# A change to a kernel

A Trainium2 kernel in Tile. Each change is traced through the code before it is run; then its result is given, and at the end why.

## The inputs

From the reference program:

~~~python
D_MODEL = 1024
BATCH = 1
SEQ = 512
DEPTH = 1
N_META = 16
D_FF = 2816
D_CONV = 512
CONV_WIDTH = 31
D_SSM = 512
SSM_GROUP = 16
N_SSM_GROUPS = D_SSM // SSM_GROUP
SSM_STATE = 64
N_BRANCHES = 2
D_IN = 2 * D_CONV + D_SSM + N_BRANCHES * D_MODEL
DT_MIN = 1e-3
DT_MAX = 1e-1
EPS = 1e-6
kernel_name = "hybrid_meta_conformer_conv_s5_gated_macaron"
~~~

The reference program's inputs, by name, type and shape:

~~~text
x: float32 [1, 512, 1024]
meta_tokens: float32 [16, 1024]
ffn1_norm: float32 [1, 1024]
ffn1_w1: float32 [1, 1024, 2816]
ffn1_w3: float32 [1, 1024, 2816]
ffn1_w2: float32 [1, 2816, 1024]
mix_norm: float32 [1, 1024]
w_in: float32 [1, 1024, 3584]
b_gate: float32 [1, 2048]
conv_dw: float32 [1, 31, 512]
conv_dw_b: float32 [1, 512]
conv_ln_g: float32 [1, 512]
conv_ln_b: float32 [1, 512]
conv_proj: float32 [1, 512, 1024]
ssm_lam_re: float32 [1, 32, 64]
ssm_lam_im: float32 [1, 32, 64]
ssm_log_dt: float32 [1, 32]
ssm_b_re: float32 [1, 32, 64, 16]
ssm_b_im: float32 [1, 32, 64, 16]
ssm_c_re: float32 [1, 32, 16, 64]
ssm_c_im: float32 [1, 32, 16, 64]
ssm_d: float32 [1, 512]
ssm_w_v: float32 [1, 512, 1024]
ssm_w_g: float32 [1, 512, 1024]
w_out: float32 [1, 1024, 1024]
ffn2_norm: float32 [1, 1024]
ffn2_w1: float32 [1, 1024, 2816]
ffn2_w3: float32 [1, 1024, 2816]
ffn2_w2: float32 [1, 2816, 1024]
final_norm: float32 [1024]
~~~

## The kernel

This version passes the check below. Parts that the changes do not touch are left out, as marked.

~~~python
import math
from contextlib import ExitStack
import concourse.bass as bass
import concourse.tile as tile
from concourse import mybir
from concourse.masks import make_identity
from concourse._compat import with_exitstack
F32 = mybir.dt.float32
F32R = mybir.dt.float32r
I32 = mybir.dt.int32
AF = mybir.ActivationFunctionType
ALU = mybir.AluOpType
P = 128
NMETA = 16
S = 512
L = S + NMETA
D = 1024
KD = D // P
FF = 2816
DC = 512
KC = DC // P
CW = 31
G = 32
H = 16
T = 8
C = L // T
CM = NMETA // T
CX = C - CM
HALF = L // 2
EPS = 1e-6
MAGIC = float(1.5 * 2 ** 23)
@with_exitstack
def tile_hybrid_block(
    ctx: ExitStack, tc: tile.TileContext,
    x, meta_tokens, ffn1_norm, ffn1_w1, ffn1_w3, ffn1_w2, mix_norm, w_in, b_gate,
    conv_dw, conv_dw_b, conv_ln_g, conv_ln_b, conv_proj,
    lam_re, lam_im, log_dt, b_re, b_im, c_re, c_im, d_skip, w_v, w_g, w_out,
    ffn2_norm, ffn2_w1, ffn2_w3, ffn2_w2, final_norm, out,
):
    nc = tc.nc
    x, out = x[0], out[0]
    (ffn1_norm, ffn1_w1, ffn1_w3, ffn1_w2, mix_norm, w_in, b_gate, conv_dw, conv_dw_b,
     conv_ln_g, conv_ln_b, conv_proj, lam_re, lam_im, log_dt, b_re, b_im, c_re, c_im, d_skip,
     w_v, w_g, w_out, ffn2_norm, ffn2_w1, ffn2_w3, ffn2_w2) = (
        a[0] for a in (ffn1_norm, ffn1_w1, ffn1_w3, ffn1_w2, mix_norm, w_in, b_gate, conv_dw,
                       conv_dw_b, conv_ln_g, conv_ln_b, conv_proj, lam_re, lam_im, log_dt,
                       b_re, b_im, c_re, c_im, d_skip, w_v, w_g, w_out, ffn2_norm, ffn2_w1,
                       ffn2_w3, ffn2_w2))
    V, A, PL = nc.vector, nc.scalar, nc.gpsimd
    cst = ctx.enter_context(tc.tile_pool(name="cst", bufs=1))
    hp = ctx.enter_context(tc.tile_pool(name="hp", bufs=9))
    op = ctx.enter_context(tc.tile_pool(name="op", bufs=1))
    rawp = ctx.enter_context(tc.tile_pool(name="rawp", bufs=4))
    wsp = ctx.enter_context(tc.tile_pool(name="wsp", bufs=7))
    tp = ctx.enter_context(tc.tile_pool(name="tp", bufs=2))
    rp = ctx.enter_context(tc.tile_pool(name="rp", bufs=2))
    psp = ctx.enter_context(tc.tile_pool(name="psp", bufs=6, space=bass.MemoryType.PSUM))
    psm = ctx.enter_context(tc.tile_pool(name="psm", bufs=2, space=bass.MemoryType.PSUM))
    seq = [0]
    def nm(s):
        seq[0] += 1
        return f"{s}_{seq[0]}"
    def one():
        return psp.tile([P, 512], F32, tag="pp", name=nm("pp"))
    def two():
        return [one()[:, :HALF], one()[:, :HALF]]
    def bank():
        return psm.tile([P, 512], F32, tag="pm", name=nm("pm"))
    def tmp():
        return tp.tile([P, L], F32, tag="t", name=nm("t"), bufs=4)
    def tmp2(tag="m", bufs=2):
        return tp.tile([P, L], F32, tag=tag, name=nm(tag), bufs=bufs)
    ident = cst.tile([P, P], F32, name="ident")
    make_identity(nc, ident)
    ones = cst.tile([P, P], F32, name="ones")
    V.memset(ones, 1.0)
    mhalf = cst.tile([P, 1], F32, name="mhalf")
    V.memset(mhalf, -0.5)
    def cols(ap, n, name):
        t = cst.tile([P, n], F32, name=name)
        A.dma_start(t, ap.rearrange("(k p) -> p k", p=P))
        return t
    h = [hp.tile([P, T, C], F32, tag="h", name=f"h{k}") for k in range(KD)]
    hv = [t.rearrange("p t c -> p (t c)") for t in h]
    xh = [op.tile([P, L], F32R, tag=f"xh{k}", name=f"xh{k}") for k in range(KD)]
    xl = [op.tile([P, L], F32R, tag=f"xl{k}", name=f"xl{k}") for k in range(KD)]
    def nat(ap):
        return ap.rearrange("p (c t) -> p t c", t=T)
    def halves(n):
        return [slice(j * HALF, (j + 1) * HALF) for j in range(2)] if n == L else [slice(0, n)]
    def split(hi, lo, src):
        A.copy(hi, src)
        V.tensor_tensor(lo, src, hi.bitcast(F32), op=ALU.subtract)
    def load_w(ap, nk, ncol=P):
        raw = rawp.tile([P, 8 * P], F32, tag="raw", name=nm("raw"))
        n = nk * ncol
        nc.sync.dma_start(raw[:, :n].rearrange("p (k c) -> p k c", k=nk),
                          ap.rearrange("(k p) c -> p k c", p=P))
        hi = wsp.tile([P, 8 * P], F32R, tag="w", name=nm("whi"))
        lo = wsp.tile([P, 8 * P], F32R, tag="w", name=nm("wlo"))
        split(hi[:, :n], lo[:, :n], raw[:, :n])
        return (hi[:, :n].rearrange("p (k c) -> p k c", k=nk),
                lo[:, :n].rearrange("p (k c) -> p k c", k=nk))
    def mm3(outs, w, mov, nk, off=0):
        wh, wl = w
        for k in range(nk):
            for j, (a, lo) in enumerate(((wh, 0), (wl, 0), (wh, 1))):
                for n, o in enumerate(outs):
                    nc.tensor.matmul(o, a[:, k, off:off + P], mov(k, n, lo),
                                     start=(k == 0 and j == 0), stop=(k == nk - 1 and j == 2))
    def operand(k, src, gcol, n):
        dh, dl = xh[k][:, :n], xl[k][:, :n]
        A.activation(dh, src, AF.Copy, scale=gcol)
        V.scalar_tensor_tensor(dl, src, gcol, dh.bitcast(F32), op0=ALU.mult, op1=ALU.subtract)
    class SumSq:
        def __init__(self, n):
            self.n, self.acc = n, None
        def add(self, src, eng=None):
            n = self.n
            sq = tmp2("sqa", 1) if self.acc is None else tmp2("sq")
            A.activation(sq[:, :n], src, AF.Square)
            if self.acc is None:
                self.acc = sq
            else:
                (eng or PL).tensor_tensor(self.acc[:, :n], self.acc[:, :n], sq[:, :n], op=ALU.add)
        def rstd(self, n_mean):
            n = self.n
            nb = -(-n // P)
            ps = bank()
            rc = cst.tile([P, 2, 8], F32, tag="rc", name=nm("rc"), bufs=2)
            if n % P:
                V.memset(rc[:, 0, nb - 1:nb], 1.0)
            for b in range(nb):
                w = min(P, n - b * P)
                nc.tensor.matmul(ps[:w, b:b + 1], self.acc[:, b * P:b * P + w], ones[:, 0:1],
                                 start=True, stop=True)
            nf, w = n // P, n % P
            V.tensor_scalar(rc[:, 0, :nf], ps[:, :nf], 1.0 / n_mean, EPS, op0=ALU.mult, op1=ALU.add)
            if w:
                V.tensor_scalar(rc[:w, 0, nf:nb], ps[:w, nf:nb], 1.0 / n_mean, EPS,
                                op0=ALU.mult, op1=ALU.add)
            PL.tensor_tensor(rc[:, 1, :nb], rc[:, 0, :nb], mhalf.to_broadcast([P, nb]), op=ALU.pow)
            r = rp.tile([P, L], F32, tag="r", name=nm("r"))
            for b in range(nb):
                w = min(P, n - b * P)
                if b % 4 == 0:
                    ps = bank()
                nc.tensor.matmul(ps[:, (b % 4) * P:(b % 4) * P + w],
                                 rc[:w, 1, b:b + 1].to_broadcast([w, P]), ident[:w, :w],
                                 start=True, stop=True)
                if b % 4 == 3 or b == nb - 1:
                    lo = b // 4 * 512
                    m = b * P + w - lo
                    V.tensor_copy(r[:, lo:lo + m], ps[:, :m])
            return r
    def mov528(k, n, lo):
        return (xl if lo else xh)[k][:, n * HALF:(n + 1) * HALF]
    def mov512(k, n, lo):
        return (xl if lo else xh)[k][:, :S]
    def movx(k, n, lo):
        return (xl if lo else xh)[k].rearrange("p (t c) -> p t c", t=T)[:, :, CM:]
    def ffn_up(w1, w3, f, r, n, take, pre=None):
        cs = slice(f * P, (f + 1) * P)
        mov = mov528 if n == L else mov512
        t1, t2 = tmp()[:, :n], tmp()[:, :n]
        for t, w, i in ((t1, w1, 0), (t2, w3, 1)):
            wt = pre[i] if pre else load_w(w[:, cs], KD)
            ps = two() if n == L else [one()]
            mm3(ps, wt, mov, KD)
            for p, sl in zip(ps, halves(n)):
                V.tensor_tensor(t[:, sl], p, r[:, sl], op=ALU.mult)
            if i == 0:
                A.activation(t1, t1, AF.Silu)
        take(t2, t1)
    class Strassen:
        def __init__(self, st, n2):
            self.n2 = n2
            self.sring = st.enter_context(tc.tile_pool(name=nm("sring"), bufs=3))
            self.pring = st.enter_context(tc.tile_pool(name=nm("pring"), bufs=1))
        def moving(self, xa, xb, put):
            n0, n1 = slice(0, self.n2), slice(self.n2, 2 * self.n2)
            ta, tb = tmp2("sq")[:, :2 * self.n2], tmp2("sq")[:, :2 * self.n2]
            t1, t2, t3, t4 = ta[:, n0], ta[:, n1], tb[:, n0], tb[:, n1]
            PL.tensor_tensor(t1, xa[:, n1], xa[:, n0], op=ALU.subtract)
            PL.tensor_tensor(t2, xb[:, n1], t1, op=ALU.subtract)
            PL.tensor_tensor(t3, xb[:, n1], xa[:, n1], op=ALU.subtract)
            PL.tensor_tensor(t4, xb[:, n0], t2, op=ALU.subtract)
            for name, t in (("11", xa[:, n0]), ("21", xb[:, n0]), ("22", xb[:, n1]),
                            ("t1", t1), ("t2", t2), ("t3", t3), ("t4", t4)):
                put(name, t)
        def stationary(self, views, kc):
            raw = []
            for v in views:
                t = rawp.tile([P, 8 * P], F32, tag="raw", name=nm("raw"))
# ... lines 195 to 199 left out
            s1, s2, s3, s4 = (self.sring.tile([P, KC * P], F32, tag="s", name=nm("s"))
# ... lines 201 to 206 left out
        def product(self, a, b, name, kc):
            t = wsp.tile([P, 8 * P], F32R, tag="w", name=nm("wp"))
            t = t[:, :2 * kc * P].rearrange("p (j k c) -> p j k c", j=2, k=kc)
            split(t[:, 0], t[:, 1], a[name])
            ps = one()[:, :self.n2]
            def run(ks=range(kc)):
                for k in ks:
                    for j, (c, lo) in enumerate(((0, 0), (1, 0), (0, 1))):
                        nc.tensor.matmul(ps, t[:, c, k, :], b[name](k, lo),
                                         start=(k == 0 and j == 0), stop=(k == kc - 1 and j == 2))
                return ps
            return run
        def parts(self):
            return (self.pring.tile([P, self.n2], F32, tag=t, name=nm(t))
                    for t in ("p1", "p5", "u2", "u3"))
        def up(self, w1, w3, f, b, take):
            n2 = self.n2
            cs = slice(f * P, (f + 2) * P)
            n0, n1 = slice(0, n2), slice(n2, 2 * n2)
            act = None
            for w in (w1, w3):
                a = self.stationary([w[k * DC:(k + 1) * DC, cs].rearrange("(k p) c -> p k c", p=P)
                                     for k in range(2)], KC)
                def run(name):
                    return self.product(a, b, name, KC)()
                c0, c1 = tmp()[:, :2 * n2], tmp()[:, :2 * n2]
                p1, p5, u2, u3 = self.parts()
                c00, c01, c10, c11 = c0[:, n0], c0[:, n1], c1[:, n0], c1[:, n1]
                A.copy(p1, run("11"))
                A.copy(p5, run("t1"))
                V.tensor_tensor(c00, run("21"), p1, op=ALU.add)
                V.tensor_tensor(u2, run("t2"), p1, op=ALU.add)
                V.tensor_tensor(u3, run("t3"), u2, op=ALU.add)
                PL.tensor_tensor(c11, p5, u3, op=ALU.add)
                PL.tensor_tensor(p5, p5, u2, op=ALU.add)
                V.tensor_tensor(c10, run("t4"), u3, op=ALU.add)
                V.tensor_tensor(c01, run("22"), p5, op=ALU.add)
                if act is None:
                    A.activation(c1, c1, AF.Silu)
                    A.activation(c0, c0, AF.Silu)
                    act = c0, c1
            take(c0, act[0])
            take(c1, act[1])
        def down(self, w2, f0, nf, b, d, ho, first, eng=None):
            n2, kc = self.n2, nf // 2
            v = w2[f0 * P:(f0 + nf) * P, d * P:(d + 2) * P].rearrange(
                "(k j p) c -> j p k c", j=2, p=P)
            a = self.stationary([v[0], v[1]], kc)
            n0, n1 = slice(0, n2), slice(n2, 2 * n2)
            h00, h01, h10, h11 = ho[0][:, n0], ho[0][:, n1], ho[1][:, n0], ho[1][:, n1]
            p1, p5, u2, u3 = self.parts()
            early = {}
            if first:
                for name in ("11", "21", "t1", "t2", "t3", "22"):
                    early[name] = self.product(a, b, name, kc)
                    early[name](range(kc - 1))
            def run(name):
                if name in early:
                    return early[name](range(kc - 1, kc))
                return self.product(a, b, name, kc)()
            def add(eng, o, x):
                eng.tensor_tensor(o, x, o, op=ALU.add)
            A.copy(p1, run("11"))
            add(PL, h00, p1)
            add(V, h00, run("21"))
            A.copy(p5, run("t1"))
            V.tensor_tensor(u2, run("t2"), p1, op=ALU.add)
            eng = eng or PL
            add(eng, p5, u2)
            add(PL, h01, p5)
            ps = run("t3")
            V.tensor_tensor(u3, ps, u2, op=ALU.add)
            add(eng, h11, p5)
            add(V, h11, ps)
            add(V, h01, run("22"))
            add(V, h10, run("t4"))
            add(PL, h10, u3)
    def operands(fast, kk, src, gain, r, b):
        n = 2 * fast.n2
        xs = []
        for k in (kk, kk + KC):
            t = tmp2()[:, :n]
            V.scalar_tensor_tensor(t, src[k], gain[:, k:k + 1], r[:, :n], op0=ALU.mult, op1=ALU.mult)
            xs.append(t)
        fast.moving(*xs, lambda name, t: split(b[name](kk, 0), b[name](kk, 1), t))
    class Hidden:
        def __init__(self, slot, n, fast=None):
            self.slot, self.n, self.fast = slot, n, fast
            self.hl = []
            self.b = {}
            self.held = None
        def take(self, c, g):
            V.tensor_tensor(c, c, g, op=ALU.mult)
            self.hl.append([self.slot()[:, :self.n] for _ in range(2)])
            split(*self.hl[-1], c)
        def take_half(self, c, g):
            V.scalar_tensor_tensor(c, c, 0.5, g, op0=ALU.mult, op1=ALU.mult)
            if self.held is None:
                self.held = c
                return
            pair, self.held = (self.held, c), None
            self.fast.moving(*pair, self.put)
        def put(self, name, t):
            o = self.slot()[:, :self.n].rearrange("p (c n) -> p c n", c=2)
            split(o[:, 0], o[:, 1], t)
            self.b.setdefault(name, []).append(o)
        def moving(self):
            return {name: lambda k, lo, o=o: o[k][:, lo] for name, o in self.b.items()}
    GH = G * H
    kd = tc.dram_tile([H, G * (2 * T - 1) * H], F32, name="kd")
    kdv = kd.rearrange("h (g l k) -> h g l k", g=G, l=2 * T - 1)
    td = tc.dram_tile([P, G * P], F32, name="td")
    bd = tc.dram_tile([P, G * P], F32, name="bd")
    cd = tc.dram_tile([P, T * GH], F32, name="cd")
    ud = tc.dram_tile([DC, L], F32, name="ud")
    yd = tc.dram_tile([DC, S], F32, name="yd")
    ucol = cst.tile([P, 2, G], F32, name="ucol")
    r8 = cst.tile([P, G], F32, name="r8")
    def prepare_ssm(prep):
        sm = {}
        def small(name):
            if name not in sm:
                sm[name] = prep.tile([P, G], F32, tag="s_" + name, name="s_" + name)
            return sm[name]
        def big(tag, name):
            return prep.tile([P, GH], F32, tag=tag, name=name)
        def g3d(t):
            return t.rearrange("p (g h) -> p g h", g=G)
        sgn = small("sgn")
        V.memset(sgn[:64, 0:1], 1.0)
        V.memset(sgn[64:, 0:1], -1.0)
        sg = sgn[:, 0:1]
        nat = prep.tile([G, 3, P], F32, name="nat")
        for j in range(2):
            cs = slice(j * 64, (j + 1) * 64)
            A.dma_start(nat[:, 0, cs], lam_re)
            A.dma_start(nat[:, 1, cs], lam_im)
        ldt = prep.tile([G, 1], F32, name="ldt")
        A.dma_start(ldt, log_dt.rearrange("(g o) -> g o", o=1))
        V.memset(nat[:, 2, :], 0.0)
        V.tensor_scalar(nat[:, 2, :], nat[:, 2, :], ldt, None, op0=ALU.add)
        ps = one()
        for j in range(3):
            nc.tensor.transpose(ps[:, j * G:(j + 1) * G], nat[:, j, :], ident[:G, :G])
        lr, li, ld = small("lr"), small("li"), small("ld")
        for j, t in enumerate((lr, li, ld)):
            V.tensor_copy(t, ps[:, j * G:(j + 1) * G])
        def ts(o, i, a, op0, b=None, op1=None):
            if op1 is None:
                V.tensor_scalar(o, i, a, None, op0=op0)
            else:
                V.tensor_scalar(o, i, a, b, op0=op0, op1=op1)
        def tt(o, a, b, op):
            V.tensor_tensor(o, a, b, op=op)
        def stt(o, a, s, b, op0, op1):
            V.scalar_tensor_tensor(o, a, s, b, op0=op0, op1=op1)
        mul, add, sub = ALU.mult, ALU.add, ALU.subtract
        nn, rr, pw = small("nn"), small("rr"), small("pw")
        ii = prep.tile([P, G], I32, name="ii")
        def exp_parts(y, em):
            ts(y, y, -87.0, ALU.max, 88.0, ALU.min)
            ts(nn, y, 1.4426950408889634, mul, MAGIC, add)
            ts(nn, nn, MAGIC, sub)
            stt(rr, nn, -0.693359375, y, mul, add)
            stt(rr, nn, 2.12194440e-4, rr, mul, add)
            cf = [1.0 / math.factorial(k) for k in range(8, 0, -1)]
            ts(em, rr, cf[0], mul)
            for c in cf[1:]:
                stt(em, em, c, rr, add, mul)
            ts(ii, nn, 127.0, add, float(2 ** 23), mul)
            V.tensor_copy(pw, ii.bitcast(F32))
        dt, ex, em, th = small("dt"), small("ex"), small("em"), small("th")
        e1 = small("e1")
        exp_parts(ld, e1)
        stt(dt, e1, 1.0, pw, add, mul)
        xx = small("xx")
        tt(xx, lr, dt, mul)
        tt(th, li, dt, mul)
# ... lines 385 to 387 left out
        stt(em, pw, -1.0, em, add, add)
        ts(nn, th, 1.0 / (2 * math.pi), mul, MAGIC, add)
        ts(nn, nn, MAGIC, sub)
        stt(th, nn, -6.28125, th, mul, add)
        stt(th, nn, -1.9350051879882812e-3, th, mul, add)
        stt(th, nn, -3.0199159819567e-7, th, mul, add)
        ts(th, th, 0.5, mul)
        ts(th, th, -1.6, ALU.max, 1.6, ALU.min)
        v2, sn, cn = small("v2"), small("sn"), small("cn")
        tt(v2, th, th, mul)
        sf = [(-1) ** k / math.factorial(2 * k + 1) for k in range(7, 0, -1)]
# ... lines 399 to 406 left out
        ts(cn, cn, 1.0, add)
        cm, sy, cy = small("cm"), small("sy"), small("cy")
        tt(cm, sn, sn, mul)
        ts(cm, cm, -2.0, mul)
        stt(sy, sn, 2.0, cn, mul, mul)
        ts(cy, cm, 1.0, add)
        pr = [None] + [small(f"ar{l}") for l in range(1, T + 1)]
        pi = [None] + [small(f"ai{l}") for l in range(1, T + 1)]
        tt(pr[1], ex, cy, mul)
        tt(pi[1], ex, sy, mul)
        nr, den, fr, fi, q = small("nr"), small("den"), small("fr"), small("fi"), small("q")
        tt(nr, em, cy, mul)
        tt(nr, nr, cm, add)
        tt(den, lr, lr, mul)
        tt(q, li, li, mul)
        tt(den, den, q, add)
        V.reciprocal(den, den)
        tt(fr, nr, lr, mul)
        tt(q, pi[1], li, mul)
        tt(fr, fr, q, add)
        tt(fr, fr, den, mul)
        tt(fi, pi[1], lr, mul)
        tt(q, nr, li, mul)
        tt(fi, fi, q, sub)
        tt(fi, fi, den, mul)
        def cmul(o_r, o_i, a_r, a_i, b_r, b_i):
            tt(o_r, a_r, b_r, mul)
            tt(q, a_i, b_i, mul)
            tt(o_i, a_r, b_i, mul)
            tt(den, a_i, b_r, mul)
            tt(o_r, o_r, q, sub)
            tt(o_i, o_i, den, add)
        for l in range(2, T + 1):
            cmul(pr[l], pi[l], pr[l // 2], pi[l // 2], pr[l - l // 2], pi[l - l // 2])
        tt(r8, ex, ex, mul)
        tt(r8, r8, r8, mul)
        tt(r8, r8, r8, mul)
        ts(sy, sy, sg, mul)
        tr, ti = small("nr"), small("fr2")
        cmul(tr, ti, cy, sy, cy, sy)
        cmul(cy, sy, tr, ti, tr, ti)
        cmul(ucol[:, 0, :], ucol[:, 1, :], cy, sy, cy, sy)
        yield
        def bc(t):
            return t.unsqueeze(2).to_broadcast([P, G, H])
        pb1, pb2 = big("b1", "pb1"), big("b2", "pb2")
        bre, bim = b_re.rearrange("g p h -> p g h"), b_im.rearrange("g p h -> p g h")
        A.dma_start(g3d(pb1)[:64], bre)
        A.dma_start(g3d(pb1)[64:], bim)
        A.dma_start(g3d(pb2)[:64], bim)
        A.dma_start(g3d(pb2)[64:], bre)
        ts(pb2[:64], pb2[:64], -1.0, mul)
        t1, t2 = big("b3", "bt1"), big("b4", "bt2")
        p1, p2 = big("b5", "p1"), big("b6", "p2")
        def lin(o, s1, m1, s2, m2, op, t, eng=PL, g=slice(0, G)):
            o = (o if len(o.shape) == 3 else g3d(o))[:, g]
            eng.tensor_tensor(g3d(t)[:, g], bc(s2)[:, g], g3d(m2)[:, g], op=mul)
            eng.tensor_tensor(o, bc(s1)[:, g], g3d(m1)[:, g], op=mul)
            eng.tensor_tensor(o, o, g3d(t)[:, g], op=op)
        lin(p1, fr, pb1, fi, pb2, add, t1)
        lin(p2, fr, pb2, fi, pb1, sub, t2)
        xm = prep.tile([P, G, T, H], F32, tag="q16", name="xm")
        xg = xm.rearrange("p g l h -> p g (l h)")
        V.tensor_copy(xm[:, :, 0, :], g3d(p1))
        for l in range(1, T):
            lin(xm[:, :, l, :], pr[l], p1, pi[l], p2, add, (t1, t2)[l % 2])
        yield
        cn1, cn2 = big("b1", "cn1"), big("b2", "cn2")
        n1, n2 = (t.rearrange("p (j q) -> p j q", j=4) for t in (cn1, cn2))
        cre, cim = (a.rearrange("(j g) h p -> (g h) j p", j=4) for a in (c_re, c_im))
        A.dma_start(n1[:, :, :64], cre)
        A.dma_start(n1[:, :, 64:], cim)
        A.dma_start(n2[:, :, :64], cim)
        A.dma_start(n2[:, :, 64:], cre)
        pc1, pc2 = bank(), bank()
        for j in range(4):
            nc.tensor.transpose(pc1[:, j * P:(j + 1) * P], n1[:, j, :], ident)
            nc.tensor.transpose(pc2[:, j * P:(j + 1) * P], n2[:, j, :], ident)
        q1, q2 = big("b7", "q1"), big("b8", "q2")
        V.tensor_scalar(q1, pc1, sg, None, op0=mul)
        V.tensor_scalar(q2, pc2, -1.0, None, op0=mul)
        yield
        d0, dk = small("d0"), big("b1", "dk")
        V.memset(d0, 0.0)
        A.dma_start(d0[:H, :], d_skip.rearrange("(g h) -> h g", h=H))
        PL.tensor_tensor(g3d(dk), bc(d0), ident[:, :H].unsqueeze(1).to_broadcast([P, G, H]), op=mul)
        iq = []
        for j in range(2):
            t = prep.tile([P, 3, P + H], F32, name=f"iq{j}")
            PL.tensor_copy(t[:, :, :P], ident.unsqueeze(1).to_broadcast([P, 3, P]))
            iq.append(t)
        for g0 in range(0, G, 3):
            n = min(3, G - g0)
            ps = bank()[:, :3 * (P + H)].rearrange("p (g q) -> p g q", g=3)
            t = iq[g0 // 3 % 2]
            PL.tensor_copy(t[:, :n, P:], g3d(q1)[:, g0:g0 + n, :])
            for g in range(n):
                nc.tensor.matmul(ps[:, g, :], xg[:, g0 + g, :], t[:, g, :], start=True, stop=True)
            V.tensor_tensor(g3d(dk)[:, g0:g0 + n, :], ps[:, :n, P:], g3d(dk)[:, g0:g0 + n, :],
                            op=add)
            stg = big(("b5", "b6")[g0 // 3 % 2], nm("bst"))[:, :n * P]
            A.copy(stg.rearrange("p (g q) -> p g q", g=n), ps[:, :n, :P])
            A.dma_start(bd[:, g0 * P:(g0 + n) * P], stg)
        zero = big("b2", "zero")
        PL.memset(zero, 0.0)
        for l in range(T - 1):
            nc.sync.dma_start(kdv[:, :, l, :], g3d(zero)[:H])
        for l in range(T):
            nc.sync.dma_start(kdv[:, :, T - 1 + l, :], g3d(dk)[l * H:(l + 1) * H])
        for l in range(T):
            nc.sync.dma_start(td[l * H:(l + 1) * H].rearrange("h (g k) -> h g k", g=G),
                        kdv[:, :, l:l + T, :].rearrange("h g l k -> h g (l k)"))
        cm_ = prep.tile([P, G, T, H], F32, tag="q16", name="cmat")
        ct = [(t1, PL), (big("b5", "ct3"), V), (t2, PL)]
        for j in range(2):
            g = slice(j * G // 2, (j + 1) * G // 2)
            for l in range(T):
                t, eng = ct[l % 3]
                lin(cm_[:, :, l, :], pr[l + 1], q1, pi[l + 1], q2, add, t, eng, g)
            nc.sync.dma_start(cd[:, j * 2048:(j + 1) * 2048], cm_[:, g].rearrange("p g l h -> p (g l h)"))
        yield
    with ExitStack() as st:
        hid = st.enter_context(tc.tile_pool(name="hid1", bufs=21))
        pst = st.enter_context(ExitStack())
        prep = pst.enter_context(tc.tile_pool(name="prep", bufs=1))
        g1 = cols(ffn1_norm, KD, "g1")
        mt = rawp.tile([P, 8 * P], F32, tag="raw", name="mt")[:NMETA, :]
        A.dma_start(mt, meta_tokens)
        A.activation(tmp()[:, :1], mhalf, AF.Silu)
        xta = prep.tile([P, 4, D], F32, tag="q16", name="xta")
        up = []
        for hf, w in ((0, ffn1_w1), (1, ffn1_w3)):
            cs = slice(hf * 512, (hf + 1) * 512)
            for k in range(4):
                nc.sync.dma_start(xta[:, k, cs], x[k * P:(k + 1) * P, cs])
            up.append(load_w(w[:, :P], KD))
        ss = SumSq(L)
        for k in range(KD):
            ps, pm = one(), one()
            ds = slice(k * P, (k + 1) * P)
            for q in range(4):
                nc.tensor.transpose(ps[:, q * P:(q + 1) * P], xta[:, q, ds], ident)
            nc.tensor.transpose(pm[:, :NMETA], mt[:, ds], ident[:NMETA, :NMETA])
            cp = V.tensor_copy if k % 2 == 0 else A.copy
            cp(h[k][:, :, CM:], nat(ps))
            cp(h[k][:, :, :CM].rearrange("p t c -> p c t"),
               pm[:, :NMETA].rearrange("p (c t) -> p c t", t=T))
            operand(k, hv[k], g1[:, k:k + 1], L)
        g2 = cols(mix_norm, KD, "g2")
        g3 = cols(ffn2_norm, KD, "g3")
        bg = cols(b_gate, 2 * KD, "bg")
        dwb = cols(conv_dw_b, KC, "dwb")
        lng = cols(conv_ln_g, KC, "lng")
        lnb = cols(conv_ln_b, KC, "lnb")
        dwn = prep.tile([P, DC], F32, tag="b8", name="dwn")[:CW, :]
        A.dma_start(dwn, conv_dw)
        dwt = cst.tile([P, KC, CW], F32, name="dwt")
        ps = bank()
        for i in range(KC):
            nc.tensor.transpose(ps[:, i * CW:(i + 1) * CW], dwn[:, i * P:(i + 1) * P],
                                ident[:CW, :CW])
        V.tensor_copy(dwt.rearrange("p k w -> p (k w)"), ps[:, :KC * CW])
        for k in range(KD):
            ss.add(hv[k])
        r = ss.rstd(D)
        ssm_steps = prepare_ssm(prep)
        ssn = SumSq(L)
        def slot():
            return hid.tile([P, L], F32R, tag="hd", name=nm("hd"))
        def down(f0, nf, hd, k):
            w = load_w(ffn1_w2[f0 * P:(f0 + nf) * P, k * P:(k + 1) * P], nf)
            ps = two()
            mm3(ps, w, lambda q, n, lo: hd.hl[q][lo][:, n * HALF:(n + 1) * HALF], nf)
            for p, sl in zip(ps, halves(L)):
                V.scalar_tensor_tensor(hv[k][:, sl], p, 0.5, hv[k][:, sl],
                                       op0=ALU.mult, op1=ALU.add)
        hd = Hidden(slot, L)
        for f in range(8):
            ffn_up(ffn1_w1, ffn1_w3, f, r, L, hd.take, up if f == 0 else None)
            if f < 4:
                next(ssm_steps)
        pst.close()
        sop = st.enter_context(tc.tile_pool(name="sop", bufs=1))
        sums = {t: [sop.tile([P, KC, HALF], F32R, name=f"q{t}{c}") for c in "hl"]
                for t in ("t4", "t1", "t2", "t3")}
        bx = {t: lambda kk, c, o=o: o[c][:, kk, :] for t, o in sums.items()}
        for t, k0, n in (("11", 0, 0), ("21", KC, 0), ("22", KC, 1)):
            bx[t] = lambda kk, c, k0=k0, n=n: mov528(k0 + kk, n, c)
        fast = Strassen(st, HALF)
        for k in range(KD):
            if k < KC:
                operands(fast, k, hv, g1, r, bx)
            down(0, 8, hd, k)
        hd = Hidden(slot, L)
        fast.up(ffn1_w1, ffn1_w3, 8, bx, hd.take)
        for f0 in (10, 16):
            hs = Hidden(slot, L, fast)
            for f in range(f0, f0 + 6, 2):
                fast.up(ffn1_w1, ffn1_w3, f, bx, hs.take_half)
                if f == 10:
                    for k in range(KD):
                        down(8, 2, hd, k)
            for k in range(0, KD, 2):
                fast.down(ffn1_w2, f0, 6, hs.moving(), k, hv[k:k + 2], k == 0,
                          V if f0 == 16 else PL)
                if f0 == 16:
                    for d in (k, k + 1):
                        operand(d, hv[d], g2[:, d:d + 1], L)
                        ssn.add(hv[d])
        r = ssn.rstd(D)
    with ExitStack() as st:
        mx = st.enter_context(tc.tile_pool(name="mx", bufs=1))
        sp = st.enter_context(tc.tile_pool(name="sp", bufs=2))
        rx = r.rearrange("p (t c) -> p t c", t=T)[:, :, CM:]
        def win(col):
            return load_w(w_in[:, col * P:(col + 1) * P], KD)
        def t8(ap):
            return ap.rearrange("p (t c) -> p t c", t=T)
        def proj(col):
            w = win(col)
            ps = two()
            mm3(ps, w, mov528, KD)
            return ps
        def scaled(dst, ps):
            for p, sl in zip(ps, halves(L)):
                V.tensor_tensor(dst[:, sl], p, r[:, sl], op=ALU.mult)
        sa, sz, ub = {}, {}, {}
        et = []
        def ssm_tables(i):
            e = mx.tile([P, 2, 8, C], F32, tag=f"e{i}", name=f"e{i}")
            cur = sp.tile([P, 2, 8], F32, tag="cur", name=nm("cur"), bufs=1)
# ... lines 638 to 642 left out
            while m < C:
                n = min(m, C - m)
                w = tmp2("sq")
                w2 = w[:, :8 * n].rearrange("p (g c) -> p g c", g=8)
                def cb(j):
                    return cur[:, j, :].unsqueeze(2).to_broadcast([P, 8, n])
                PL.tensor_tensor(ec[:, :, m:m + n], ec[:, :, :n], cb(0), op=ALU.mult)
                PL.tensor_tensor(w2, es[:, :, :n], cb(1), op=ALU.mult)
# ... lines 651 to 655 left out
                if m < C:
                    w3 = sp.tile([P, 16], F32, tag="tw3", name=nm("tw3"), bufs=1).rearrange("p (a g) -> p a g", a=2)
# ... lines 658 to 660 left out
                    PL.tensor_tensor(cur[:, 0], cur[:, 0], w3[:, 0], op=ALU.subtract)
                    PL.tensor_scalar(cur[:, 1], w3[:, 1], 2.0, None, op0=ALU.mult)
            et.append(e)
        def ssm_in(i):
            ps = proj(8 + i)
            u = tmp2()
            scaled(u, ps)
            nc.sync.dma_start(ud[i * P:(i + 1) * P, :], u)
            ut = sp.tile([P, 8, C], F32, tag="u", name=nm("u"), bufs=4)
            for lag in range(T):
                t = T - 1 - lag
                nc.sync.dma_start(ut[lag * H:(lag + 1) * H],
                            ud[i * P:(i + 1) * P, t * C:(t + 1) * C]
                            .rearrange("(g h) c -> h g c", h=H))
            ub[i] = ut
        def swap(dst, src):
            A.dma_start(dst[:64], src[64:])
            A.dma_start(dst[64:], src[:64])
        def f2(t):
            return t.rearrange("p g c -> p (g c)")
        def smat(name):
            return sp.tile([P, 4 * P], F32, tag="smat", name=nm(name), bufs=3)
        def ssm_state(i):
            pb = [bank(), bank()]
            for j in range(2):
                g0 = i * 8 + j * 4
                bm = smat("bm")
                nc.sync.dma_start(bm, bd[:, g0 * P:(g0 + 4) * P])
                for g in range(4):
                    nc.tensor.matmul(pb[j][:, g * C:(g + 1) * C], bm[:, g * P:(g + 1) * P],
                                     ub[i][:, j * 4 + g, :], start=True, stop=True)
            a = sp.tile([P, 8, C], F32, tag="a", name=nm("a"))
            b = sp.tile([P, 8, C], F32, tag="b", name=nm("b"))
            ec, es = et[i][:, 0], et[i][:, 1]
            for j in range(2):
                A.copy(f2(a)[:, j * HALF:(j + 1) * HALF], pb[j][:, :HALF])
            swap(b, a)
            PL.tensor_tensor(a, a, ec, op=ALU.mult)
            V.tensor_tensor(b, b, es, op=ALU.mult)
            V.tensor_tensor(a, a, b, op=ALU.add)
            z = sp.tile([P, 8, C], F32, tag="a", name=nm("z"))
# ... lines 702 to 705 left out
            b = sp.tile([P, 8, C], F32, tag="b", name=nm("zb"))
            swap(b, z)
            s = sp.tile([P, 8, C + 1], F32, tag="s", name=nm("s"))
# ... lines 709 to 713 left out
        def ssm_out(i):
# ... lines 715 to 735 left out
            yy = mx.tile([P, 2, 8 * C], F32R, tag=f"e{i}", name=f"yy{i}")
# ... lines 737 to 740 left out
        def conv_in(i):
            pv, pg = proj(i), proj(KC + i)
            z = mx.tile([P, 2 * T - 1, C + 2], F32, tag=f"z{i}", name=f"z{i}")
# ... lines 744 to 752 left out
            acc[i] = mx.tile([P, S], F32, tag=f"acc{i}", name=f"acc{i}")
# ... lines 754 to 768 left out
        def some_taps(n):
            with tc.high_priority(offset=-300):
                some_taps_(n)
        def some_taps_(n):
            for _ in range(min(n, len(taps))):
                tap(*taps.pop(0))
            for _ in range(min((n + 2) // 3, len(taps3))):
                tap(*taps3.pop(0))
        def gates(us, tags):
            res = []
            for j, u in enumerate(us):
                w = win(12 + u)
                ps = one()
                mm3([ps], w, movx, KD)
                gt = mx.tile([P, S], F32, tag=tags[j], name=nm("gate"))
                V.tensor_tensor(t8(gt), t8(ps), rx, op=ALU.mult)
                A.activation(gt, gt, AF.Sigmoid, bias=bg[:, u:u + 1])
                res.append(gt)
            return res
        def w512(w, d):
            return load_w(w[:, d * P:(d + 2) * P], KC, 2 * P)
        yhl = {}
        gs = []
        def gates_s(d):
            gs.extend(gates((KD + d, KD + d + 1), (f"gs{d}", f"gs{d + 1}")))
# ... lines 794 to 836 left out
        V.tensor_tensor(sm_, acc[0], acc[1], op=ALU.add)
        V.tensor_tensor(sm_, sm_, acc[2], op=ALU.add)
        V.tensor_tensor(sm_, sm_, acc[3], op=ALU.add)
        ps = bank()
        nc.tensor.matmul(ps, ones, sm_, start=True, stop=True)
        mean = tmp2()[:, :S]
        A.mul(mean, ps, 1.0 / DC)
        sq = SumSq(S)
# ... lines 845 to 849 left out
        for i in range(KC):
            V.tensor_tensor(acc[i], acc[i], rc, op=ALU.mult)
            A.activation(acc[i], acc[i], AF.Silu, bias=lnb[:, i:i + 1], scale=lng[:, i:i + 1])
            zz = mx.tile([P, 2, S], F32R, tag=f"z{i}", name=f"zz{i}")
# ... lines 854 to 857 left out
        ml = [mx.tile([P, 2, 8 * C], F32R, tag=f"e{i}", name=f"ml{i}") for i in range(4)]
        for d in range(0, KD, 2):
# ... lines 860 to 862 left out
            for j in range(2):
# ... lines 864 to 868 left out
                m0 = mx.tile([P, S], F32R, tag=f"gs{d + j}", name=f"mh{d + j}")
# ... lines 870 to 874 left out
        for d in range(KD):
# ... lines 876 to 878 left out
            hd = hp.tile([P, T * C], F32, tag="h", name=f"hx{d}")[:, :S]
# ... lines 880 to 885 left out
    with ExitStack() as st:
        fin = st.enter_context(tc.tile_pool(name="fin", bufs=1))
        N2 = S // 2
        id2 = fin.tile([P, P], F32, name="id2")
        V.tensor_scalar(id2, ident, 2.0, None, op0=ALU.mult)
        sc = [0]
        def slot():
            q = sc[0] % 21
            sc[0] += 1
            if q < 5:
                return fin.tile([P, S], F32R, tag=f"e{q}", name=nm("hd"))
            q -= 5
            return op.tile([P, L], F32R, tag=f"x{'hl'[q % 2]}{q // 2}", name=nm("hd"))[:, :S]
        tparts = {t: [fin.tile([P, KC, N2], F32R, tag=f"q{t}{c}", name=f"q{t}{c}") for c in "hl"]
                  for t in ("11", "21", "22", "t1", "t2", "t3", "t4")}
        bx = {t: lambda kk, c, o=o: o[c][:, kk, :] for t, o in tparts.items()}
        fast = Strassen(st, N2)
        f0 = 0
# ... lines 904 to 920 left out
        gfb = fin.tile([P, D], F32, tag="q11h", name="gfb")
        A.dma_start(gfb, final_norm.rearrange("(o d) -> o d", o=1).broadcast_to([P, D]))
        wts = []
        for q in range(nf):
            raw = rawp.tile([P, 8 * P], F32, tag="raw", name=nm("raw"))
            nc.sync.dma_start(raw, ffn2_w2[(f0 + q) * P:(f0 + q + 1) * P, :])
            if q < 3:
                a = fin.tile([P, D], F32R, tag=f"qt{q + 1}h", name=f"fh{q}")
                b = fin.tile([P, D], F32R, tag=f"qt{q + 1}l", name=f"fl{q}")
            else:
                a = wsp.tile([P, 8 * P], F32R, tag="w", name=nm("whi"))
                b = wsp.tile([P, 8 * P], F32R, tag="w", name=nm("wlo"))
            split(a, b, raw)
            wts.append((a, b))
        for m in range(4):
            tk = slice(m * P, (m + 1) * P)
            ssq = fin.tile([P, 2], F32, tag="ssq", name=nm("ssq"), bufs=2)
            rs = fin.tile([P, 2], F32, tag="rs", name=nm("rs"), bufs=2)
            o = rawp.tile([P, 8 * P], F32, tag="raw", name=nm("o"))
# ... lines 940 to 959 left out
_INS = ["x", "meta_tokens", "ffn1_norm", "ffn1_w1", "ffn1_w3", "ffn1_w2", "mix_norm", "w_in",
# ... lines 961 to 963 left out
def kernel(**inputs):
# ... lines 965 to 971 left out
    for name in _INS:
        a = _np.ascontiguousarray(inputs[name])
        arrays[f"in_{name}_dram"] = a
        args.append(nc.dram_tensor(f"in_{name}_dram", a.shape, _mybir.dt.from_np(a.dtype), kind="ExternalInput").ap())
    args.append(nc.dram_tensor("out_0_dram", (1, S, D), _mybir.dt.float32, kind="ExternalOutput").ap())
# ... lines 977 to 981 left out
~~~

## The check

Each version is built for the chip and then run in the instruction-level simulator with its race detector on. The run must end, and the outputs must be finite and agree with the reference within bounds. A version can fail by a data race, a semaphore race, a deadlock, NaN or inf, wrong values, a read of memory that it has not written, or a refusal by the build. The simulator fills memory that was never written with NaN and refuses most reads of bytes that still belong to an earlier tile. Tile gives a tile its slot at its first write; tiles of one tag take their slots in the order in which the code first writes them, while other ready work may be reordered; a deadlock over slots is found when the kernel is built. The race detector takes semaphore waits and drains, with what follows from them, as order. Queue order serves between TensorE's matmuls and transposes, except in the row-tile case below; on another engine it does not order a compute instruction's write after an earlier compute instruction's read, whatever the distance. It also counts as data races, when nothing orders them, two engines on one PSUM bank and 32-partition quadrant, reads included; two matmuls from different row tiles of one tiling mode into one bank and quadrant; and two Pool instructions in which different Q7 cores both read or both write the same 16 partitions, the cores being counted from each operand's start partition. A wait on an engine's compute instruction covers its earlier compute instructions. Most reads of SBUF or PSUM bytes last written under another tensor's name are refused, padding included.

## Change 1, to the kernel above

~~~diff
--- before.py
+++ after.py
@@ -1,4 +1,5 @@
 import math
+from collections import deque
 from contextlib import ExitStack
 import concourse.bass as bass
 import concourse.tile as tile
@@ -324,19 +325,23 @@
     r8 = cst.tile([P, G], F32, name="r8")
     def prepare_ssm(prep):
         sm = {}
-        def small(name):
+        scratch = prep.tile([P, 32, G], F32, tag="x4", name="scratch")
+        keep = prep.tile([P, 2 * T + 4, G], F32, name="keep")
+        def small(name, of=scratch):
             if name not in sm:
-                sm[name] = prep.tile([P, G], F32, tag="s_" + name, name="s_" + name)
-            return sm[name]
-        def big(tag, name):
-            return prep.tile([P, GH], F32, tag=tag, name=name)
+                n = sum(1 for t, _ in sm.values() if t is of)
+                sm[name] = of, n
+            t, n = sm[name]
+            return t[:, n, :]
+        def big(name):
+            return prep.tile([P, GH], F32, name=name)
         def g3d(t):
             return t.rearrange("p (g h) -> p g h", g=G)
-        sgn = small("sgn")
+        sgn = small("sgn", keep)
         V.memset(sgn[:64, 0:1], 1.0)
         V.memset(sgn[64:, 0:1], -1.0)
         sg = sgn[:, 0:1]
-        nat = prep.tile([G, 3, P], F32, name="nat")
+        nat = tmp2()[:G, :3 * P].rearrange("g (j p) -> g j p", j=3)
         for j in range(2):
             cs = slice(j * 64, (j + 1) * 64)
             A.dma_start(nat[:, 0, cs], lam_re)
@@ -410,11 +415,12 @@
         ts(cm, cm, -2.0, mul)
         stt(sy, sn, 2.0, cn, mul, mul)
         ts(cy, cm, 1.0, add)
-        pr = [None] + [small(f"ar{l}") for l in range(1, T + 1)]
-        pi = [None] + [small(f"ai{l}") for l in range(1, T + 1)]
+        pr = [None] + [small(f"ar{l}", keep) for l in range(1, T + 1)]
+        pi = [None] + [small(f"ai{l}", keep) for l in range(1, T + 1)]
         tt(pr[1], ex, cy, mul)
         tt(pi[1], ex, sy, mul)
-        nr, den, fr, fi, q = small("nr"), small("den"), small("fr"), small("fi"), small("q")
+        nr, den, q = small("nr"), small("den"), small("q")
+        fr, fi = small("fr", keep), small("fi", keep)
         tt(nr, em, cy, mul)
         tt(nr, nr, cm, add)
         tt(den, lr, lr, mul)
@@ -447,105 +453,113 @@
         cmul(cy, sy, tr, ti, tr, ti)
         cmul(ucol[:, 0, :], ucol[:, 1, :], cy, sy, cy, sy)
         yield
-        def bc(t):
-            return t.unsqueeze(2).to_broadcast([P, G, H])
-        pb1, pb2 = big("b1", "pb1"), big("b2", "pb2")
+        n1, n2 = (tmp2()[:, :4 * P].rearrange("p (j q) -> p j q", j=4) for _ in range(2))
+        cre, cim = (a.rearrange("(j g) h p -> (g h) j p", j=4) for a in (c_re, c_im))
+        A.dma_start(n1[:, :, :64], cre)
+        A.dma_start(n1[:, :, 64:], cim)
+        A.dma_start(n2[:, :, :64], cim)
+        A.dma_start(n2[:, :, 64:], cre)
+        q1, q2 = big("q1"), big("q2")
+        for o, n, m in ((q1, n1, sg), (q2, n2, -1.0)):
+            ps = one()
+            for j in range(4):
+                nc.tensor.transpose(ps[:, j * P:(j + 1) * P], n[:, j, :], ident)
+            V.tensor_scalar(o, ps, m, None, op0=mul)
+        pb1, pb2 = big("pb1"), big("pb2")
         bre, bim = b_re.rearrange("g p h -> p g h"), b_im.rearrange("g p h -> p g h")
         A.dma_start(g3d(pb1)[:64], bre)
         A.dma_start(g3d(pb1)[64:], bim)
         A.dma_start(g3d(pb2)[:64], bim)
         A.dma_start(g3d(pb2)[64:], bre)
         ts(pb2[:64], pb2[:64], -1.0, mul)
-        t1, t2 = big("b3", "bt1"), big("b4", "bt2")
-        p1, p2 = big("b5", "p1"), big("b6", "p2")
-        def lin(o, s1, m1, s2, m2, op, t, eng=PL, g=slice(0, G)):
-            o = (o if len(o.shape) == 3 else g3d(o))[:, g]
-            eng.tensor_tensor(g3d(t)[:, g], bc(s2)[:, g], g3d(m2)[:, g], op=mul)
-            eng.tensor_tensor(o, bc(s1)[:, g], g3d(m1)[:, g], op=mul)
-            eng.tensor_tensor(o, o, g3d(t)[:, g], op=op)
-        lin(p1, fr, pb1, fi, pb2, add, t1)
-        lin(p2, fr, pb2, fi, pb1, sub, t2)
-        xm = prep.tile([P, G, T, H], F32, tag="q16", name="xm")
-        xg = xm.rearrange("p g l h -> p g (l h)")
-        V.tensor_copy(xm[:, :, 0, :], g3d(p1))
-        for l in range(1, T):
-            lin(xm[:, :, l, :], pr[l], p1, pi[l], p2, add, (t1, t2)[l % 2])
-        yield
-        cn1, cn2 = big("b1", "cn1"), big("b2", "cn2")
-        n1, n2 = (t.rearrange("p (j q) -> p j q", j=4) for t in (cn1, cn2))
-        cre, cim = (a.rearrange("(j g) h p -> (g h) j p", j=4) for a in (c_re, c_im))
-        A.dma_start(n1[:, :, :64], cre)
-        A.dma_start(n1[:, :, 64:], cim)
-        A.dma_start(n2[:, :, :64], cim)
-        A.dma_start(n2[:, :, 64:], cre)
-        pc1, pc2 = bank(), bank()
-        for j in range(4):
-            nc.tensor.transpose(pc1[:, j * P:(j + 1) * P], n1[:, j, :], ident)
-            nc.tensor.transpose(pc2[:, j * P:(j + 1) * P], n2[:, j, :], ident)
-        q1, q2 = big("b7", "q1"), big("b8", "q2")
-        V.tensor_scalar(q1, pc1, sg, None, op0=mul)
-        V.tensor_scalar(q2, pc2, -1.0, None, op0=mul)
-        yield
-        d0, dk = small("d0"), big("b1", "dk")
+        Q = 8
+        def bc(t, g):
+            return t[:, g].unsqueeze(2).to_broadcast([P, Q, H])
+        def part(name):
+            return prep.tile([P, Q, H], F32, tag=name, name=nm(name))
+        d0 = small("d0", keep)
         V.memset(d0, 0.0)
         A.dma_start(d0[:H, :], d_skip.rearrange("(g h) -> h g", h=H))
-        PL.tensor_tensor(g3d(dk), bc(d0), ident[:, :H].unsqueeze(1).to_broadcast([P, G, H]), op=mul)
-        iq = []
-        for j in range(2):
-            t = prep.tile([P, 3, P + H], F32, name=f"iq{j}")
-            PL.tensor_copy(t[:, :, :P], ident.unsqueeze(1).to_broadcast([P, 3, P]))
-            iq.append(t)
-        for g0 in range(0, G, 3):
-            n = min(3, G - g0)
-            ps = bank()[:, :3 * (P + H)].rearrange("p (g q) -> p g q", g=3)
-            t = iq[g0 // 3 % 2]
-            PL.tensor_copy(t[:, :n, P:], g3d(q1)[:, g0:g0 + n, :])
-            for g in range(n):
-                nc.tensor.matmul(ps[:, g, :], xg[:, g0 + g, :], t[:, g, :], start=True, stop=True)
-            V.tensor_tensor(g3d(dk)[:, g0:g0 + n, :], ps[:, :n, P:], g3d(dk)[:, g0:g0 + n, :],
-                            op=add)
-            stg = big(("b5", "b6")[g0 // 3 % 2], nm("bst"))[:, :n * P]
-            A.copy(stg.rearrange("p (g q) -> p g q", g=n), ps[:, :n, :P])
-            A.dma_start(bd[:, g0 * P:(g0 + n) * P], stg)
-        zero = big("b2", "zero")
+        iq = prep.tile([P, 3, P + H], F32, name="iq")
+        PL.tensor_copy(iq[:, :, :P], ident.unsqueeze(1).to_broadcast([P, 3, P]))
+        def turns(o, l, m1, m2, g, t, eng=PL):
+            eng.tensor_tensor(t, bc(pi[l], g), m2, op=mul)
+            eng.tensor_tensor(o, bc(pr[l], g), m1, op=mul)
+            eng.tensor_tensor(o, o, t, op=add)
+        for j in range(G // Q):
+            yield
+            g = slice(j * Q, (j + 1) * Q)
+            p1, p2 = g3d(pb1)[:, g], g3d(pb2)[:, g]
+            t1, t2 = part("t1"), part("t2")
+            PL.tensor_tensor(t1, bc(fi, g), p2, op=mul)
+            PL.tensor_tensor(t2, bc(fi, g), p1, op=mul)
+            PL.tensor_tensor(p1, bc(fr, g), p1, op=mul)
+            PL.tensor_tensor(p2, bc(fr, g), p2, op=mul)
+            PL.tensor_tensor(p1, p1, t1, op=add)
+            PL.tensor_tensor(p2, p2, t2, op=sub)
+            xm = prep.tile([P, Q, T, H], F32, tag="x4", name=nm("xm"))
+            PL.tensor_copy(xm[:, :, 0, :], p1)
+            for l in range(1, T):
+                turns(xm[:, :, l, :], l, p1, p2, g, part(f"t{l % 2 + 1}"))
+            PL.tensor_tensor(p1, bc(d0, g), ident[:, :H].unsqueeze(1).to_broadcast([P, Q, H]),
+                             op=mul)
+            for b in range(0, Q, 3):
+                n, g0 = min(3, Q - b), j * Q + b
+                ps = bank()[:, :3 * (P + H)].rearrange("p (g q) -> p g q", g=3)
+                PL.tensor_copy(iq[:, :n, P:], g3d(q1)[:, g0:g0 + n, :])
+                for i in range(n):
+                    nc.tensor.matmul(ps[:, i, :], xm[:, b + i].rearrange("p l h -> p (l h)"),
+                                     iq[:, i, :], start=True, stop=True)
+                V.tensor_tensor(p1[:, b:b + n], ps[:, :n, P:], p1[:, b:b + n], op=add)
+                stg = tmp2()[:, :n * P]
+                A.copy(stg.rearrange("p (g q) -> p g q", g=n), ps[:, :n, :P])
+                nc.sync.dma_start(bd[:, g0 * P:(g0 + n) * P], stg)
+        zero = tmp2()[:H, :GH]
         PL.memset(zero, 0.0)
         for l in range(T - 1):
-            nc.sync.dma_start(kdv[:, :, l, :], g3d(zero)[:H])
+            nc.sync.dma_start(kdv[:, :, l, :], g3d(zero))
         for l in range(T):
-            nc.sync.dma_start(kdv[:, :, T - 1 + l, :], g3d(dk)[l * H:(l + 1) * H])
+            nc.sync.dma_start(kdv[:, :, T - 1 + l, :], g3d(pb1)[l * H:(l + 1) * H])
         for l in range(T):
             nc.sync.dma_start(td[l * H:(l + 1) * H].rearrange("h (g k) -> h g k", g=G),
-                        kdv[:, :, l:l + T, :].rearrange("h g l k -> h g (l k)"))
-        cm_ = prep.tile([P, G, T, H], F32, tag="q16", name="cmat")
-        ct = [(t1, PL), (big("b5", "ct3"), V), (t2, PL)]
-        for j in range(2):
-            g = slice(j * G // 2, (j + 1) * G // 2)
+                              kdv[:, :, l:l + T, :].rearrange("h g l k -> h g (l k)"))
+        for j in range(G // Q):
+            yield
+            g = slice(j * Q, (j + 1) * Q)
+            cm_ = prep.tile([P, Q, T, H], F32, tag="x4", name=nm("cmat"))
             for l in range(T):
-                t, eng = ct[l % 3]
-                lin(cm_[:, :, l, :], pr[l + 1], q1, pi[l + 1], q2, add, t, eng, g)
-            nc.sync.dma_start(cd[:, j * 2048:(j + 1) * 2048], cm_[:, g].rearrange("p g l h -> p (g l h)"))
+                turns(cm_[:, :, l, :], l + 1, g3d(q1)[:, g], g3d(q2)[:, g], g,
+                      part(f"t{l % 2 + 1}"))
+            nc.sync.dma_start(cd[:, j * Q * P:(j + 1) * Q * P],
+                              cm_.rearrange("p g l h -> p (g l h)"))
         yield
     with ExitStack() as st:
-        hid = st.enter_context(tc.tile_pool(name="hid1", bufs=21))
+        hid = st.enter_context(tc.tile_pool(name="hid1", bufs=1))
+        sop = st.enter_context(tc.tile_pool(name="sop", bufs=1))
+        fast = Strassen(st, HALF)
         pst = st.enter_context(ExitStack())
         prep = pst.enter_context(tc.tile_pool(name="prep", bufs=1))
         g1 = cols(ffn1_norm, KD, "g1")
         mt = rawp.tile([P, 8 * P], F32, tag="raw", name="mt")[:NMETA, :]
         A.dma_start(mt, meta_tokens)
         A.activation(tmp()[:, :1], mhalf, AF.Silu)
-        xta = prep.tile([P, 4, D], F32, tag="q16", name="xta")
+        early = 12
+        xt = {}
         up = []
         for hf, w in ((0, ffn1_w1), (1, ffn1_w3)):
             cs = slice(hf * 512, (hf + 1) * 512)
             for k in range(4):
-                nc.sync.dma_start(xta[:, k, cs], x[k * P:(k + 1) * P, cs])
+                t = hid.tile([P, L], F32, tag=f"hd{4 * hf + k}", name=nm("xt"))[:, :512]
+                nc.sync.dma_start(t, x[k * P:(k + 1) * P, cs])
+                xt[hf, k] = t
             up.append(load_w(w[:, :P], KD))
         ss = SumSq(L)
         for k in range(KD):
             ps, pm = one(), one()
             ds = slice(k * P, (k + 1) * P)
+            xs = slice(k % 4 * P, (k % 4 + 1) * P)
             for q in range(4):
-                nc.tensor.transpose(ps[:, q * P:(q + 1) * P], xta[:, q, ds], ident)
+                nc.tensor.transpose(ps[:, q * P:(q + 1) * P], xt[k // 4, q][:, xs], ident)
             nc.tensor.transpose(pm[:, :NMETA], mt[:, ds], ident[:NMETA, :NMETA])
             cp = V.tensor_copy if k % 2 == 0 else A.copy
             cp(h[k][:, :, CM:], nat(ps))
@@ -558,7 +572,7 @@
         dwb = cols(conv_dw_b, KC, "dwb")
         lng = cols(conv_ln_g, KC, "lng")
         lnb = cols(conv_ln_b, KC, "lnb")
-        dwn = prep.tile([P, DC], F32, tag="b8", name="dwn")[:CW, :]
+        dwn = tmp()[:CW, :DC]
         A.dma_start(dwn, conv_dw)
         dwt = cst.tile([P, KC, CW], F32, name="dwt")
         ps = bank()
@@ -571,8 +585,11 @@
         r = ss.rstd(D)
         ssm_steps = prepare_ssm(prep)
         ssn = SumSq(L)
+        ring = deque((hid, f"hd{q}") for q in range(early))
         def slot():
-            return hid.tile([P, L], F32R, tag="hd", name=nm("hd"))
+            pool, tag = ring[0]
+            ring.rotate(-1)
+            return pool.tile([P, L], F32R, tag=tag, name=nm("hd"))
         def down(f0, nf, hd, k):
             w = load_w(ffn1_w2[f0 * P:(f0 + nf) * P, k * P:(k + 1) * P], nf)
             ps = two()
@@ -580,32 +597,31 @@
             for p, sl in zip(ps, halves(L)):
                 V.scalar_tensor_tensor(hv[k][:, sl], p, 0.5, hv[k][:, sl],
                                        op0=ALU.mult, op1=ALU.add)
-        hd = Hidden(slot, L)
-        for f in range(8):
-            ffn_up(ffn1_w1, ffn1_w3, f, r, L, hd.take, up if f == 0 else None)
-            if f < 4:
-                next(ssm_steps)
-        pst.close()
-        sop = st.enter_context(tc.tile_pool(name="sop", bufs=1))
         sums = {t: [sop.tile([P, KC, HALF], F32R, name=f"q{t}{c}") for c in "hl"]
                 for t in ("t4", "t1", "t2", "t3")}
         bx = {t: lambda kk, c, o=o: o[c][:, kk, :] for t, o in sums.items()}
         for t, k0, n in (("11", 0, 0), ("21", KC, 0), ("22", KC, 1)):
             bx[t] = lambda kk, c, k0=k0, n=n: mov528(k0 + kk, n, c)
-        fast = Strassen(st, HALF)
+        hd = Hidden(slot, L)
+        for f in range(4):
+            ffn_up(ffn1_w1, ffn1_w3, f, r, L, hd.take, up if f == 0 else None)
+            if f in (1, 3):
+                next(ssm_steps)
         for k in range(KD):
             if k < KC:
                 operands(fast, k, hv, g1, r, bx)
-            down(0, 8, hd, k)
-        hd = Hidden(slot, L)
-        fast.up(ffn1_w1, ffn1_w3, 8, bx, hd.take)
-        for f0 in (10, 16):
+            down(0, 4, hd, k)
+        for f0 in (4, 10, 16):
             hs = Hidden(slot, L, fast)
             for f in range(f0, f0 + 6, 2):
+                if f == 6:
+                    pst.close()
+                    hid2 = st.enter_context(tc.tile_pool(name="hid2", bufs=1))
+                    ring.extendleft((hid2, f"hd{q}") for q in range(21 - early))
                 fast.up(ffn1_w1, ffn1_w3, f, bx, hs.take_half)
-                if f == 10:
-                    for k in range(KD):
-                        down(8, 2, hd, k)
+                if f < 6:
+                    for _ in range(8):
+                        next(ssm_steps)
             for k in range(0, KD, 2):
                 fast.down(ffn1_w2, f0, 6, hs.moving(), k, hv[k:k + 2], k == 0,
                           V if f0 == 16 else PL)
~~~

### Trace

1. The diff, hunk by hunk.
 - Import: `deque`.
 - `prepare_ssm` head: `small` hands out rows of `scratch` (tag `x4`) or `keep`; `big` takes a name only; `nat` moves to `tmp2()`, tag `m`.
 - Middle: `pr`, `pi`, `fr`, `fi` go to `keep`.
 - Tail: `q1`, `q2` made earlier; `b` and `c` tables made in slices of Q = 8 groups; one `iq`; `pb1` doubles as `dk`; `zero` and staging in tag `m`; more yields.
 - Pools: `hid` by tags, `sop` and Strassen pools opened before `prep`, x loaded into `hd0..hd7`.
 - `dwn` moves to tag `t`; `slot` walks `ring`.
 - FFN1: four plain chunks, then three Strassen groups from 4; `hid2` opened at f = 6.

2. Rows of `keep`: sgn 0, ar1..ar8 1 to 8, ai1..ai8 9 to 16, fr 17, fi 18, d0 19. That is 20 rows, and the shape has 2*8+4 = 20. Rows of `scratch`, printed: lr li ld nn rr pw dt ex em th e1 xx v2 sn cn cm sy cy nr den q fr2, 22 of 32. Two short blocks are left out; they are not guessed at, and 10 rows remain.

3. Is a `scratch` row read after `xm` takes tag `x4`? Reads after the first yield are `sg`, `fr`, `fi`, `pr`, `pi`, `d0`, all in `keep`. `r8` and `ucol` live in `cst`. The last `scratch` access is the `cmul` into `ucol`. Sizes match: 32*32*4 = 4096 bytes and 8*8*16*4 = 4096. `xm` simply waits for the release.

4. Do `big` tiles collide when no tag is given? `cols` uses the same form, `cst.tile([P, n], F32, name=name)`, with bufs=1 and g1, g2 and bg alive together, so the name serves as the tag. q1, q2, pb1, pb2 are distinct.

5. Generator count. Yields: 1 after `ucol`, 4 in the first loop, 4 in the second, 1 at the end: 10. Calls: f = 1 and 3 give 2; f = 4 satisfies `if f < 6` and gives 8. Call 1 ends at `ucol`; call 2 makes q1, q2, loads pb1, pb2, d0 and stops before j = 0; calls 3 to 6 run j = 0..3, the sixth also the `kd`/`td` DMAs; calls 7 to 10 write `cd`. There is no StopIteration, and everything is traced before `pst.close()` at f = 6.

6. Algebra. Old p1 = fr*pb1 + fi*pb2 and p2 = fr*pb2 - fi*pb1. New: t1 = fi*p2 and t2 = fi*p1 are taken before either is overwritten, then p1 = fr*p1 + t1, p2 = fr*p2 - t2. Equal. `turns` gives pr*m1 + pi*m2, the old `lin` with add, for both tables; index l+1 reaches pr[8], which exists.

7. Is p1 overwritten too soon by `PL.tensor_tensor(p1, bc(d0, g), ident...)`? The reads by `xm` for l = 0..7 precede it in the code, and Tile's access tracking orders same-tile reads and writes. Each j touches only its 8 groups of pb1. Trips b = 0, 3, 6 have n = 3, 3, 2; g0 for j = 3 is 24, 27, 30; 30+2 = 32. Output partition is l*16+h, so `g3d(pb1)[l * H:(l + 1) * H]` is the old `dk` row block. The d0 rows above 16 are memset, and the first 16 come from DMA.

8. PSUM: `ps` is one bank, 3*144 = 432 floats. V reads columns P: and A reads :P of the same bank; the two engines must not overlap there, and Tile serializes same-bank pairs within a tensor. The transposes into `one()` for q1, q2 fill all 512 columns before `V.tensor_scalar(o, ps, m, ...)`. GpSimd operands (xm, p1, t, iq, zero, ident) are all SBUF, as the Trainium skill's PSUM page demands, and all start at partition 0, so the cores keep their own 16 partitions.

9. Output layouts: `cd` columns j*1024 to (j+1)*1024 in order g, l, h match the former 2048-wide writes. `bd` offset g0*128 is unchanged. `zero` is [16, 512], fully memset, and the seven DMAs read that. `kdv` blocks 0..6 are zero and 7..14 data; `td` reads l..l+7, up to 14.

10. Tag `m` (2 slots): first writes come as nat, n1, n2, the eight `operands` tiles, twelve `stg`, `zero`. Each is consumed without needing a later one, except that `operands` reads its tiles in pairs, which two slots allow; n1 and n2 are alive together, which two slots allow after `nat` is transposed. `nat` columns: rows 0 and 1 by DMA for both 64-halves, row 2 by memset, 3*128 = 384 under 528. Tags `t1`, `t2`: at most one of each is alive. Tag `x4`: scratch, four xm, four cmat in a line. No cycle appears.

11. Tag `t` has 4 slots; `dwn` is read by four transposes and then freed before `ffn_up`. Its [31, 512] bytes are all loaded.

12. x loading: `xt[hf, k]` holds rows k*128 and columns hf*512. The read `xt[k // 4, q][:, xs]` with xs from k%4 gives column k*128. For k = 7: half 1, columns 384 to 512, global 896 to 1024. Right. Slots hd0..hd7 are next written by `take`, after the transposes' release.

13. Ring. Plain chunks take hd0..hd7. up(4) makes seven puts: hd8..hd11, hd0, hd1, hd2; the last three wait for `down(0, 4, hd, k)`, traced earlier. The ring head is now hd3. `extendleft` puts nine `hid2` entries in front in reverse. up(6) and up(8) need 14: nine from hid2, then hd3..hd7. Live: 7+14 = 21, all distinct. Group 10 starts at hd8, whose readers are group 4's downs, already traced. The full cycle of 21 repeats for group 16.

14. Coverage: 0..3, 4..9, 10..15, 16..21 is 22 chunks = 2816/128. Factor 0.5 is applied in `down` for plain chunks and in `take_half` for the others. `operands` at k reads hv[k] and hv[k+4] before `down` modifies either. It rewrites xh/xl after the four `ffn_up` calls have read them.

15. Space in bytes per partition. Common: cst about 2336, hp 19008, op 33792, rawp 16384, wsp 28672, tp 19008, rp 4224, sum 123424. Adding hid 12*2112 = 25344, sop 33792, sring 6144, pring 4224 gives 192928. prep: x4 4096, keep 2560, ii 128, ldt 32, four big 8192, iq 1728, t1 and t2 1024, sum 17760. Total 210688, under 212992 (the Trainium skill's SBUF page: about 208 KiB usable). After the close, hid2 9*2112 = 19008 gives 211936, identical to this scope's former peak of 123424+44352+33792+6144+4224, which fitted.

16. Pool nesting: hid, sop, sring, pring, then prep, closed last-in first-out, then hid2 on top. hid2 covers the bytes of `prep`; its writes begin in up(6), and the readers of prep (the cd DMAs and PL among them) are traced before, so Tile's releases order them, as with the earlier `sop` over `prep`.

17. `down(first)` for group 4 opens six products with kc = 3: six `pp` banks and six `w` tiles of 7. The other `pp` holders are done. t4 takes the seventh `w`, and its bank comes after `11` is consumed.

18. Weighing. No fault was met. The riskiest new access is `hid2` over `prep` with the ring order; it is closed by all ten `next` calls before `pst.close()` and by 21 distinct slots. Space is the next risk and does not exceed the former peak. The forecast is a pass, with the unseen `small` calls as residual doubt.

Verdict before the run: it passes the check (chance of passing: 87 in 100).

### Result

The version passed the check.

## Why change 1 passed

A near version deadlocked:

~~~text
DeadlockException: Deadlock detected!
Tile hd_346_2281 (needed by I-2282, InstTensorCopy from kernel.py::92) is waiting for a slot of tag 'hd8' of pool 'hid1' (bufs=1); all of that tag's slots are held by hd_215_1672.
Tile hd_347_2284 (needed by I-2285, InstTensorCopy from kernel.py::92) is waiting for a slot of tag 'hd9' of pool 'hid1' (bufs=1); all of that tag's slots are held by hd_216_1675.
Tile hd_439_2718 (needed by I-2719, InstTensorCopy from kernel.py::92) is waiting for a slot of tag 'hd2' of pool 'hid1' (bufs=1); all of that tag's slots are held by hd_221_1690.
[cut]
~~~

From that version to this one:

~~~diff
--- before.py
+++ after.py
@@ -1,3 +1,4 @@
 import math
+from collections import deque
 from contextlib import ExitStack
 import concourse.bass as bass
@@ -585,11 +586,9 @@
         ssm_steps = prepare_ssm(prep)
         ssn = SumSq(L)
-        sc = [0]
-        late = []
+        ring = deque((hid, f"hd{q}") for q in range(early))
         def slot():
-            q = sc[0] % (21 if late else early)
-            sc[0] += 1
-            pool = hid if q < early else late[0]
-            return pool.tile([P, L], F32R, tag=f"hd{q}", name=nm("hd"))
+            pool, tag = ring[0]
+            ring.rotate(-1)
+            return pool.tile([P, L], F32R, tag=tag, name=nm("hd"))
         def down(f0, nf, hd, k):
             w = load_w(ffn1_w2[f0 * P:(f0 + nf) * P, k * P:(k + 1) * P], nf)
@@ -616,10 +615,11 @@
             hs = Hidden(slot, L, fast)
             for f in range(f0, f0 + 6, 2):
-                if f == 8:
+                if f == 6:
                     pst.close()
-                    late.append(st.enter_context(tc.tile_pool(name="hid2", bufs=1)))
+                    hid2 = st.enter_context(tc.tile_pool(name="hid2", bufs=1))
+                    ring.extendleft((hid2, f"hd{q}") for q in range(21 - early))
                 fast.up(ffn1_w1, ffn1_w3, f, bx, hs.take_half)
-                if f < 8:
-                    for _ in range(4):
+                if f < 6:
+                    for _ in range(8):
                         next(ssm_steps)
             for k in range(0, KD, 2):
~~~

The tightest place is the hidden-tile slots of group 4. `hs.moving()` is read only by `fast.down` after three `fast.up` calls, so 3 × 7 = 21 tiles are alive together. The counts and slots below come from the code.

In the near version, 8 plain tiles and the 7 of the chunk at 4 use counts 0 to 14, ending hd8..hd11, hd0, hd1, hd2. The chunk at 6 still counts modulo 12 and takes hd3..hd9. Its hd8 and hd9 are held by tiles of the chunk at 4, exactly `hd_215_1672` and `hd_216_1675`. The chunk at 8 uses counts 22 to 28 modulo 21, hd1..hd7; its hd2 meets `hd_221_1690`. The readers are the products of `fast.down`, and each of them also needs a tile of the chunk at 8, which waits for its slot: no product can finish and give up its bank, so nothing frees these slots.

Here `ring.extendleft(...)` at `if f == 6` puts nine `hid2` slots ahead of hd3, the next old one. The 14 remaining tiles take those nine and hd3..hd7. Moving the close alone would still give count 21 slot hd0, which is live (not run). All ten `next` calls still precede `pst.close()`, because `if f < 6` now makes eight. Deciding rule, from the message: a tile waits while its tag's slots are held.

On a chip. No chip run of this version is shown, and a pass in the simulator leaves that open.

The trace in hindsight. Step 13 decided it: seven live tiles at hd8..hd11, hd0..hd2, then nine new slots plus hd3..hd7, 21 distinct. That is the point where the near version deadlocks. Step 5's ten calls and step 15's sums, 210688 and 211936 bytes, recount correctly.

Steps 2 and 15 rest partly on left-out lines: further `small` names or tiles could stand there. The pass settles that the rows and the space suffice, and that reusing tag `m` and `x4` makes no cycle in the build.

To carry over. When a slot rotation is enlarged in mid-use, list which slots are live at the switch and run the order on until the first reader that frees them. A counter taken modulo the new size can land on a live slot even when the total number of slots suffices.
